# A change to a kernel

A Trainium2 kernel in raw Bass. Each change is traced through the code before it is run; then its result is given, and at the end why.

## The inputs

From the reference program:

~~~python
D_MODEL = 1024
BATCH = 1
SEQ = 256
DEPTH = 1
MEM_LEN = 256
MOBA_HEADS = D_MODEL // 128
MOBA_HEAD_DIM = 64
MOBA_WIDTH = MOBA_HEADS * MOBA_HEAD_DIM
MOBA_BLOCK = 256
MOBA_TOPK = 3
MOBA_Q_CHUNK = 32
GLA_HEADS = 4
GLA_VAL_DIM = (D_MODEL // 2) // GLA_HEADS
GLA_KEY_DIM = GLA_VAL_DIM // 2
GLA_K_WIDTH = GLA_HEADS * GLA_KEY_DIM
GLA_V_WIDTH = GLA_HEADS * GLA_VAL_DIM
GLA_GATE_RANK = 16
GLA_GATE_TEMP = 16.0
GLA_CHUNK = 64
MIX_WIDTH = MOBA_WIDTH + GLA_V_WIDTH
IN_SPLITS = (MOBA_WIDTH, MOBA_WIDTH, MOBA_WIDTH, GLA_K_WIDTH, GLA_K_WIDTH, GLA_V_WIDTH, GLA_V_WIDTH, GLA_GATE_RANK)
IN_WIDTH = 3 * MOBA_WIDTH + 2 * GLA_K_WIDTH + 2 * GLA_V_WIDTH + GLA_GATE_RANK
XATTN_HEADS = 4
XATTN_HEAD_DIM = D_MODEL // XATTN_HEADS
D_FF = 4 * D_MODEL
LN_EPS = 1e-5
RMS_EPS = 1e-6
DEEPNORM_ALPHA = (2.0 * DEPTH) ** 0.25
DEEPNORM_BETA = (8.0 * DEPTH) ** -0.25
kernel_name = "hymba_moba_gla_deepnorm_layer"
_drawn_inputs = setup_inputs
def setup_inputs(seed: int = 0) -> dict:
    key = jax.random.key(seed)
    ks = jax.random.split(key, 32)
    f32 = jnp.float32
    def nrm(k, shape, fan_in, gain=1.0):
        return jax.random.normal(k, shape, f32) * (gain * fan_in ** -0.5)
    L = DEPTH
    b = DEEPNORM_BETA
    in_gains = (1.0, 1.0, b, 1.0, 1.0, b, 1.0, 1.0)
    pieces = [nrm(ks[10 + i], (L, D_MODEL, w), D_MODEL, g) for i, (w, g) in enumerate(zip(IN_SPLITS, in_gains))]
    w_in = jnp.concatenate(pieces, axis=-1)
    xkv = jnp.concatenate([nrm(ks[20], (L, D_MODEL, D_MODEL), D_MODEL), nrm(ks[21], (L, D_MODEL, D_MODEL), D_MODEL, b)], axis=-1)
    return {
        "x": jax.random.normal(ks[0], (BATCH, SEQ, D_MODEL), f32),
        "mem": jax.random.normal(ks[1], (BATCH, MEM_LEN, D_MODEL), f32),
        "w_in": w_in,
        "w_gate_up": nrm(ks[2], (L, GLA_GATE_RANK, GLA_K_WIDTH), GLA_GATE_RANK),
        "b_gate": 0.1 * jax.random.normal(ks[3], (L, GLA_K_WIDTH), f32),
        "gla_norm_g": 1.0 + 0.02 * jax.random.normal(ks[4], (L, GLA_VAL_DIM), f32),
        "w_mix_o": nrm(ks[5], (L, MIX_WIDTH, D_MODEL), MIX_WIDTH, b),
        "ln1_g": 1.0 + 0.02 * jax.random.normal(ks[6], (L, D_MODEL), f32),
        "ln1_b": 0.02 * jax.random.normal(ks[7], (L, D_MODEL), f32),
        "w_xq": nrm(ks[8], (L, D_MODEL, D_MODEL), D_MODEL),
        "w_xkv": xkv,
        "w_xo": nrm(ks[9], (L, D_MODEL, D_MODEL), D_MODEL, b),
        "ln2_g": 1.0 + 0.02 * jax.random.normal(ks[22], (L, D_MODEL), f32),
        "ln2_b": 0.02 * jax.random.normal(ks[23], (L, D_MODEL), f32),
        "w_ff1": nrm(ks[24], (L, D_MODEL, D_FF), D_MODEL, b),
        "w_ff2": nrm(ks[25], (L, D_FF, D_MODEL), D_FF, b),
        "ln3_g": 1.0 + 0.02 * jax.random.normal(ks[26], (L, D_MODEL), f32),
        "ln3_b": 0.02 * jax.random.normal(ks[27], (L, D_MODEL), f32),
    }
def setup_inputs(seed=0):
    import zlib
    import numpy as np
    out = dict(_drawn_inputs(seed))
    spreads = {}
    factors = {'w_gate_up': 2.839,
     'b_gate': 7.089,
     'gla_norm_g': 25.296,
     'ln1_g': 2.716,
     'ln1_b': 2.861,
     'ln2_g': 7.664,
     'ln2_b': 7.863,
     'ln3_g': 7.821,
     'ln3_b': 8.73}
    for name, (base, spread) in spreads.items():
        noise = np.random.default_rng([zlib.crc32(name.encode()), seed]).standard_normal(out[name].shape)
        drawn = base * np.exp(spread * noise) if base else spread * noise
        out[name] = __import__('jax').numpy.asarray(drawn.astype(out[name].dtype))
    for name, factor in factors.items():
        out[name] = (out[name] * factor).astype(out[name].dtype)
    return out
~~~

## The kernel

This version passes the check below. Parts that the changes do not touch are left out, as marked.

~~~python
from contextlib import ExitStack
import numpy as np
import concourse.bass as bass
from concourse import mybir
D = 1024
S = 256
P = 128
HA, DA = 8, 64
HG, DK, DV = 4, 64, 128
CHUNK = 64
RANK = 16
HX, DX = 4, 256
# ... lines 13 to 21 left out
N_CONST = C_MASK + len(LEVELS) * P
# ... lines 23 to 27 left out
S_A = {"A11": 0, "A22": 1, "A12": 2, "S3": 3, "S1": 4, "S2": 5, "S4": 6}
# ... lines 29 to 48 left out
def shape_constants():
# ... lines 50 to 52 left out
    early = (q + CHUNK) % P
# ... lines 54 to 60 left out
CHUNKS = [
# ... lines 62 to 124 left out
def build(nc, x, lead, memT, w_in, w_glr, w_gate_up, b_gate, gla_norm_g, w_mix_o, ln1_g, ln1_b, w_xq, w_xkv,
# ... lines 126 to 131 left out
    with ctx:
        def sb(name, shape, dt=f32):
            return ctx.enter_context(nc.sbuf_tensor(name, shape, dt))
        def sem(name):
            return ctx.enter_context(nc.semaphore(name))
# ... lines 137 to 140 left out
        actA_hi, actA_lo = actA[:, 0], actA[:, 1]
# ... lines 142 to 152 left out
        sums = sb("sums", [P, 2 * HA])
# ... lines 154 to 168 left out
        with ExitStack() as first:
            const = first.enter_context(nc.sbuf_tensor("const", [P, N_CONST], f32))
            probs = first.enter_context(nc.sbuf_tensor("probs", [P, HA * 384], f32))
            probsT = first.enter_context(nc.sbuf_tensor("probsT", [P, HA * 384], f32))
            qk = first.enter_context(nc.sbuf_tensor("qk", [P, 2048], f32))
            values = first.enter_context(nc.sbuf_tensor("values", [P, 2048], f32))
# ... lines 175 to 179 left out
        at = dict(const=0, probs=N_CONST)
        at["probsT"] = at["probs"] + HA * 384
        at["qk"] = at["probsT"] + HA * 384
        at["values"] = at["qk"] + 2048
        at["gla"] = at["values"] + 2048
        at["att"] = at["gla"] + 2560
        at["reset"] = at["att"] + 1536
        at["qkdiag"] = at["reset"] + 512
        def shared(name, a, b):
            return again[:, at[name] + a:at[name] + b]
# ... lines 190 to 193 left out
        lev = [qk[:, 1024 + 512 * b:1536 + 512 * b] for b in range(2)] + [probsT[:, 2048:2560], probsT[:, 2560:3072]]
        va = values[:, 0:1024].rearrange("p (t n) -> p t n", t=2)
# ... lines 196 to 201 left out
        memkT = probs[:, 0:2048].rearrange("p (m s) -> p m s", m=8)
        lng = probs[:, 2048:3072]
        memk_halves = [v.rearrange("p (m h s) -> p m h s", m=2, h=2) for v in
                       (probs[:, 0:1024], probs[:, 1024:2048], values[:, 0:1024])]
        memk_halves.append(probsT[:, 0:2048].rearrange("p (m c h s) -> p m c h s", m=2, c=2, h=2)[:, :, 1])
        memv = probsT[:, 0:2048].rearrange("p (t n) -> p t n", t=2)
        lnb = probsT[:, 2048:3072]
        cprobs = qk[:, :].rearrange("p (h t m) -> p h t m", h=HX, t=2)
        mem_hi_pieces = [shared("att", 0, 512), shared("att", 512, 1024), shared("att", 1024, 1536),
                         shared("reset", 0, 512), shared("qkdiag", 0, 512), shared("gla", 2048, 2560),
                         shared("const", C_DIST, C_DIST + 512), shared("const", C_DIST + 512, C_DIST + 1024)]
        mem_pieces = [memkT[:, 2 * h:2 * h + 2, :].rearrange("p m s -> p (m s)") for h in range(HX)] \
            + [memv[:, m, c * 512:(c + 1) * 512] for c in range(2) for m in range(2)]
        mem_lo_pieces = [shared("probs", 512 * h, 512 * h + 512) for h in range(HX)] \
            + [shared("probsT", m * D + c * 512, m * D + (c + 1) * 512) for c in range(2) for m in range(2)]
        cq_hi, cq_lo = shared("values", 0, 2048).rearrange("p (m s) -> p m s", m=8), actB_lo
        cprobsT_hi = shared("gla", 0, 2048).rearrange("p (h m s) -> p h m s", h=HX, m=2)
        cprobsT_lo = actB_hi[:].rearrange("p (h m) s -> p h m s", h=HX)
        yT_half = qk[:, 0:512].rearrange("p (m s) -> p m s", m=4)
        emptied_by = [v.rearrange("p (b n) -> p b n", b=2) for v in (const[:, 384:1408], probs[:, 2048:3072])]
        emptied = emptied_by[0]
        hidden = [qk[:, 1024 * b:1024 * (b + 1)] for b in range(2)]
        hidden_parts = qk[:, :].rearrange("p (b n) -> p b n", b=2)[:, :, 0:512]\
            .rearrange("p b (m t s) -> p b m t s", m=2, t=2)
        flatB = actB[:].rearrange("p r k s -> p (r k s)")
        blocks = [flatB[:, 0:1792], flatB[:, 1792:3584], shared("probsT", 0, 1792)]
        sums_w = probs[:, 0:2048]
        down_hi = [again[:, at["values"]:at["values"] + 3584], w_hi[:, 0].rearrange("p h n -> p (h n)")[:, 0:3584]]
        down_lo = [again[:, at["values"] + 3584:at["values"] + 7168],
                   w_lo[:, 0].rearrange("p h n -> p (h n)")[:, 0:3584]]
        first_product = emptied[:, 0, :]
        first_and_sixth, with_fifth, with_seventh = [sums_w[:, n * 512:(n + 1) * 512] for n in range(1, 4)]
        rows_difference = with_seventh
        mean_diag, minus_ident = sums_w[:, 0:P], sums_w[:, P:2 * P]
        lev_q = [v[:, at:at + 256].rearrange("p (a s) -> p a s", a=4) for at in (0, 256) for v in (reset, qkdiag)]
        wglr_split = shared("probs", 0, 1024).rearrange("p (k n) -> p k n", k=8)
        wglr_parts = wglr_split.rearrange("p k (r h n) -> p k r h n", r=4, h=2)
        wglr_thrice = wglr[:].unsqueeze(2).to_broadcast([P, 8, 3, RANK])
        pair_words = [v[:, 768 * j:768 * (j + 1)].bitcast(u16) for v in (probs, probsT) for j in range(HA // 2)]
        probs_words, planes = pair_words[0:4], pair_words[4:8]
        def by_word(v):
# ... lines 243 to 248 stand in the diff
        bank_full = [sem(f"bank_full{b}") for b in range(8)]
        bank_free = [sem(f"bank_free{b}") for b in range(8)]
        raw_in = [sem(f"raw_in{r}") for r in range(RAW)]
        hi_done = sem("hi_done")
        lo_done = sem("lo_done")
        early_in = [sem(f"early_in{n}") for n in range(len(EARLY_LOADS))]
        wglr_zeroed, wglr_hi, wglr_lo = map(sem, ("wglr_zeroed", "wglr_hi", "wglr_lo"))
        wgu_hi, wgu_lo, glr_hi = map(sem, ("wgu_hi", "wgu_lo", "glr_hi"))
        early_hi, early_lo, first_x_hi = sem("early_hi"), sem("early_lo"), sem("first_x_hi")
        pool_lo = sem("pool_lo")
        rows_used = sem("rows_used")
        wglr_in, wgu_in, const_in, masks_in = map(sem, ("wglr_in", "wgu_in", "const_in", "masks_in"))
        small_in, x_in = sem("small_in"), sem("x_in")
        ln_in = [sem(f"ln_in{n}") for n in range(3)]
        out_done = sem("out_done")
        dve_link, act_link, pool_link = sem("dve_link"), sem("act_link"), sem("pool_link")
        zabs_done, softplus_done, cum_done = map(sem, ("zabs_done", "softplus_done", "cum_done"))
        masked_done = [sem(f"masked_done{r}") for r in range(2)]
        reset_done, att_zeroed, headsel_done, half_done = map(sem, ("reset_done", "att_zeroed", "headsel_done", "half_done"))
        bias_done, score_done, exp_done, prob_done = map(sem, ("bias_done", "score_done", "exp_done", "prob_done"))
        planes_made, probsT_made = sem("planes_made"), sem("probsT_made")
        turned_in = [sem(f"turned_in{j}") for j in range(HA // 2)]
        mix_hi = sem("mix_hi")
        right_done = sem("right_done")
        cright_done, cq_lo_done = sem("cright_done"), sem("cq_lo_done")
        expr_done, gate_done = sem("expr_done"), sem("gate_done")
        expo_done, decay_done, lev_done, qkdiag_done = map(sem, ("expo_done", "decay_done", "lev_done", "qkdiag_done"))
        ssq_done, meansq_done, rms_done, glao_done = map(sem, ("ssq_done", "meansq_done", "rms_done", "glao_done"))
        var_done, rstd_done, ln_done = map(sem, ("var_done", "rstd_done", "ln_done"))
        seeded = sem("seeded")
        yT_lo = sem("yT_lo")
        xT_hi = sem("xT_hi")
        cneg_done, cexp_done, cprob_done = map(sem, ("cneg_done", "cexp_done", "cprob_done"))
        mem_hi, mem_lo, mem_sum = sem("mem_hi"), sem("mem_lo"), sem("mem_sum")
        cq_hi_done, cT_hi_done = sem("cq_hi_done"), sem("cT_hi_done")
        cross_hi = sem("cross_hi")
        sq_done = sem("sq_done")
        up_hi, up_lo, up_full, up_free = map(sem, ("up_hi", "up_lo", "up_full", "up_free"))
        down_raw_hi, down_raw_lo = sem("down_raw_hi"), sem("down_raw_lo")
        t3_in = [sem(f"t3_in{r}") for r in range(2)]
        t2_made, t1_t4_made, wsum_hi, wsum_lo = map(sem, ("t2_made", "t1_t4_made", "wsum_hi", "wsum_lo"))
# ... lines 290 to 306 left out
        def freed(name):
            return bank_free[FILL[name][0]]
# ... lines 309 to 328 left out
        def early_part(act_part, w_part, k0, k1, a, b):
            if a < S:
                return act_part[:, k0:k1, :]
# ... lines 332 to 338 left out
        def _(sp):
            def chunk_source(c, half):
                name, kind, at = CHUNKS[c]
                w = weights[name]
                if kind == "cols":
                    return w[half * 512:(half + 1) * 512, at:at + 512].rearrange("(a p) n -> p a n", p=P)
                return w[at + half * 256:at + (half + 1) * 256, :].rearrange("(a p) n -> p a n", p=P)
# ... lines 346 to 424 left out
        def _(pool):
# ... lines 426 to 429 left out
            pool.memset(reset[:, :].rearrange("p (c s) -> p c s", s=CHUNK)[:, :, 0:1], 0.0).then_inc(reset_done, 1)
# ... lines 431 to 438 left out
            for h in range(HA):
                pool.tensor_scalar(probsT[:, h * 384:(h + 1) * 384], const[:, C_DIST:C_DIST + 384],
                                   SLOPES[h] * DA ** 0.5, None, ALU.mult).then_inc(bias_done, 1)
# ... lines 442 to 481 left out
            def lo_half(u, half):
                cut = slice(half * 1024, (half + 1) * 1024)
                pool.wait_ge(hi_done, hi_count(u))
                pool.tensor_tensor(w_lo[:, 0, 1, cut], half_view(u)[:, cut], w_hi[:, 0, 1, cut].bitcast(f32),
                                   ALU.subtract).then_inc(pool_lo, 1)
# ... lines 487 to 511 left out
            sl = (slice(None), slice(4, 8), slice(0, P))
            pool.tensor_tensor(actA_lo[sl], yT_half, actA_hi[sl].bitcast(f32), ALU.subtract)\
# ... lines 514 to 527 left out
        def _(act):
            def hi(u, dst, chunk=None):
# ... lines 530 to 536 left out
                act.copy(dst, half_view(u)).then_inc(hi_done, 1)
            def hi_half(c, half):
                hi(unit(c, half), w_hi[:, c % 2, half, :], c)
            def evacuate(name, dst, scale=None):
                b = wait_full(act, name)
                if scale is None:
                    return act.copy(dst, b[:, :]).then_inc(freed(name), 1)
                return act.mul(dst, b[:, :], scale).then_inc(freed(name), 1)
            def right(name):
                b = wait_full(act, name)
                dst, scale = block_home[name]
                if scale is None:
                    act.copy(dst, b[:, S:2 * S]).then_inc(right_done, 1)
                else:
                    act.mul(dst, b[:, S:2 * S], scale).then_inc(right_done, 1)
            act.wait_ge(half_done, 1)
            act.copy(diag[:], minus_half[:])
            for n, k0, k1, a, b in EARLY_CUTS[1:]:
                act.wait_ge(early_in[n], 16)
                act.copy(early_part(actA_hi, w_hi, k0, k1, a, b), early_raw[:, k0:k1, a:b]).then_inc(early_hi, 1)
                if n == WGLR_BEHIND and b == EARLY_ROW:
                    act.wait_ge(wglr_in, 16)
                    act.wait_ge(wglr_zeroed, 1)
                    act.copy(wglr_parts[:, :, 0:3, 0, :], wglr_thrice).then_inc(wglr_hi, 1)
# ... lines 561 to 565 left out
            act.copy(glrT[:], bank[4][0:6 * RANK, 0:S]).then_inc(glr_hi, 1)
# ... lines 567 to 569 left out
            act.copy(wgu_split[:], wgu[:]).then_inc(wgu_hi, 1)
# ... lines 571 to 581 left out
                right(f"qa{m}")
            hi_half(3, 1)
            for m in range(4):
                right(f"ka{m}")
            def exps(h):
                for t, (a, b) in enumerate(((0, P), (P, 3 * P))):
                    if t == 0:
                        act.wait_ge(score_done, h + 1)
                    else:
                        wait_out(act, f"score{h}")
                    v = probs[:, h * 384 + a:h * 384 + b]
                    act.activation(v, v, ACT.Exp, bias=negmax[:, 2 * h + t:2 * h + t + 1], scale=-1.0,
                                   accum_out=sums[:, 2 * h + t:2 * h + t + 1]).then_inc(exp_done, 1)
            def exp_r(t):
                b = wait_full(act, f"rg{t}")
                act.activation(sg[:, t, :], b[:, :], ACT.Exp, scale=-1.0).then_inc(expr_done, 1)
            def join_planes(j):
                act.wait_ge(turned_in[j], 16)
                act.copy(by_word(planes[j]), by_plane(probs_words[j])).then_inc(probsT_made, 1)
            hi_half(4, 0)
            evacuate("va0", va[:, 0, :])
            exps(0)
            exps(1)
            hi_half(4, 1)
            exps(2)
            exps(3)
            evacuate("va1", va[:, 1, :])
            hi_half(5, 0)
            hi_half(5, 1)
            exps(4)
            exps(5)
            exp_r(0)
            exps(6)
            exps(7)
            exp_r(1)
            hi(MEM_UNIT, actB_hi[:].rearrange("p a s -> p (a s)"))
            join_planes(0)
            hi_half(6, 0)
            join_planes(1)
            evacuate("vg0", vg[:, 0, :])
            hi_half(6, 1)
# ... lines 623 to 629 stand in the diff
            def seed(bank_at, t, c):
                act.mul(bank_at[:, :], X[:, t, c * 512:(c + 1) * 512], ALPHA).then_inc(seeded, 1)
            def decay(n):
                act.wait_ge(expo_done, n + 1)
                act.activation(expo[n % 2], expo[n % 2], ACT.Exp, scale=1.0 / GATE_TEMP).then_inc(decay_done, 1)
            def memk(h, m):
                evacuate(f"xk{h}{m}", memk_halves[h][:, m].rearrange("p h s -> p (h s)"))
            decay(0)
            join_planes(2)
            evacuate("vg1", vg[:, 1, :])
            join_planes(3)
            act.wait_ge(probsT_made, 2)
            memk(0, 0)
            decay(1)
            memk(0, 1)
            b = wait_full(act, "diag")
            act.copy(diag[:], b[:, 0:8]).then_inc(freed("diag"), 1)
            hi_half(7, 0)
            hi_half(7, 1)
            mix(0, "pv0")
            mix(1, "pv1")
            decay(2)
            memk(1, 0)
            decay(3)
            memk(1, 1)
            hi_half(8, 0)
            decay(4)
            memk(2, 0)
            hi_half(8, 1)
            memk(2, 1)
            decay(5)
            memk(3, 0)
            decay(6)
            memk(3, 1)
            decay(7)
            act.wait_ge(x_in, 16)
            wait_out(act, "xk21")
            seed(bank[FILL["mo00"][0]], 0, 0)
            hi_half(9, 0)
            evacuate("xv00", memv[:, 0, 0:512])
            for r in range(2):
                b = wait_full(act, f"off{r}")
                act.copy(attoff.rearrange("p (f r) s -> p f r s", r=2)[:, :, r, :],
                         b[:, 0:S].rearrange("p (f s) -> p f s", f=2)).then_inc(freed(f"off{r}"), 1)
# ... lines 674 to 691 left out
            def piece(k, name=None):
# ... lines 693 to 699 left out
                act.copy(mem_hi_pieces[k], src).then_inc(mem_hi, 1)
            def xpose(n, name):
                t, c = divmod(n % 4, 2)
                b = wait_full(act, name)
                act.copy(actA_hi[:, 4 * c:4 * c + 4, t * P:(t + 1) * P],
# ... lines 705 to 715 left out
            def cq_right(h, m):
                b = wait_full(act, f"xq{h}{m}")
                act.copy(cprobs[:, h, m, :], b[:, S:2 * S]).then_inc(cright_done, 1)
            def cq(h):
                for m in range(2):
                    wait_out(act, f"xq{h}{m}")
                act.copy(cq_hi[:, 2 * h:2 * h + 2, :], cprobs[:, h]).then_inc(cq_hi_done, 1)
            def cexps(h):
                act.wait_ge(cneg_done, h + 1)
                b = wait_full(act, f"cs{h}")
                for t in range(2):
# ... lines 727 to 729 left out
                    i.then_inc(cexp_done if t == 0 else freed(f"cs{h}"), 1)
            def cT(h):
                b = wait_full(act, f"cpt{h}")
                act.copy(cprobsT_hi[:, h, :, :].rearrange("p m s -> p (m s)"), b[:, :]).then_inc(cT_hi_done, 1)
            def cross(h):
                b = wait_full(act, f"cpv{h}")
                act.copy(actB_hi[:, 2 * h:2 * h + 2, :], b[:, :].rearrange("p (m s) -> p m s", m=2)).then_inc(cross_hi, 1)
# ... lines 737 to 773 left out
            def up_high(p):
# ... lines 775 to 780 left out
                act.copy(w_hi[:, 1, p % 2, :], half_view(u)).then_inc(up_hi, 1)
            def down_high(q):
# ... lines 783 to 792 left out
                act.copy(down_hi[q % 2][:, 0:2048], half_view(u)).then_inc(down_raw_hi, 1)
            def wsum_high(q):
# ... lines 795 to 804 left out
                act.copy(down_hi[q % 2][:, 2048:3584], sums_w[:, 0:1536]).then_inc(wsum_hi, 1)
            def empty(p, m):
# ... lines 807 to 810 left out
                act.copy(emptied_by[p % 2][:, m], bank[UP_BANK[n] if n < 2 else 7][:, :]).then_inc(up_free, 1)
# ... lines 812 to 818 left out
            def hidden_high(p):
# ... lines 820 to 826 left out
                act.copy(blocks[p % 3][:, 0:width], hidden[p % 2][:, first:first + width]).then_inc(a_hi, 1)
            def first_pieces_high():
                wait_out(act, "ht1")
                act.copy(blocks[0][:, 0:384], hidden[0][:, 128:512]).then_inc(first_a_hi, 1)
            def first_sums_high():
                act.wait_ge(asum_made, 1)
                act.copy(blocks[0][:, 384:896], hidden[0][:, 512:1024]).then_inc(a_hi, 1)
            def first_relu(t):
                wait_full(act, f"hid{t}")
                act.activation(emptied[:, t], bank[FILL[f"hid{t}"][0]][:, :], ACT.Relu).then_inc(freed(f"hid{t}"), 1)
            def seed_product(name, src, scale=ALPHA):
                act.mul(bank[P_BANK[name]][:, :], src, scale).then_inc(seeded, 1)
            def first_hidden(t):
# ... lines 840 to 843 left out
                act.copy(hidden_parts[:, :, :, t, :], b[:, :].rearrange("p (b m s) -> p b m s", b=2, m=2))\
                    .then_inc(freed(f"ht{t}"), 1)
# ... lines 846 to 887 left out
            act.copy(first_product, bank[P_BANK["P1"]][:, :]).then_inc(p1_copied, 1)
# ... lines 889 to 905 left out
        def _(dve):
# ... lines 907 to 911 left out
            def lo(u, dst, hi_part):
                dve.wait_ge(hi_done, hi_count(u))
                dve.tensor_tensor(dst, half_view(u), hi_part.bitcast(f32), ALU.subtract).then_inc(lo_done, 1)
# ... lines 915 to 918 left out
            dve.tensor_copy(actA_hi[:, 0:1, :], early_raw[:, 0:1, 0:S]).then_inc(first_x_hi, 1)
            for n, (load, k0, k1, a, b) in enumerate(EARLY_CUTS):
# ... lines 921 to 924 left out
                dve.tensor_tensor(early_part(actA_lo, w_lo, k0, k1, a, b), early_raw[:, k0:k1, a:b],
                                  early_part(actA_hi, w_hi, k0, k1, a, b).bitcast(f32), ALU.subtract).then_inc(early_lo, 1)
                if load == WGLR_BEHIND and b == EARLY_ROW:
                    dve.wait_ge(wglr_hi, 1)
                    dve.tensor_tensor(wglr_parts[:, :, 0:3, 1, :], wglr_thrice, wglr_parts[:, :, 0:3, 0, :].bitcast(f32),
                                      ALU.subtract).then_inc(wglr_lo, 1)
            def left(name):
                b = wait_full(dve, name)
                dve.wait_ge(right_done, block_order.index(name) + 1)
                dst, scale = block_home[name]
                if scale is None:
                    dve.tensor_tensor(dst, b[:, 0:S], dst, ALU.add).then_inc(freed(name), 1)
                else:
                    dve.scalar_tensor_tensor(dst, b[:, 0:S], scale, dst, ALU.mult, ALU.add).then_inc(freed(name), 1)
            low_rows = slice(2 * RANK, 4 * RANK)
            b = wait_full(dve, "glr")
            dve.wait_ge(glr_hi, 1)
            dve.tensor_tensor(glrT[low_rows, :], b[low_rows, 0:S], glrT[low_rows, :].bitcast(f32), ALU.subtract)\
                .then_inc(freed("glr"), 1)
# ... lines 944 to 946 left out
            low_rows = slice(4 * RANK, 6 * RANK)
            dve.wait_ge(wgu_hi, 1)
            dve.tensor_tensor(wgu_split[low_rows, :], wgu[low_rows, :], wgu_split[low_rows, :].bitcast(f32), ALU.subtract)\
# ... lines 950 to 956 left out
            for f in range(2):
                i = dve.tensor_scalar(zlin[:, f * S:(f + 1) * S], b[:, f * S:(f + 1) * S], bgate[:, f:f + 1], None, ALU.add)
                i.then_inc(freed("z") if f == 1 else dve_link, 1)
# ... lines 960 to 965 left out
            link(dve.scalar_tensor_tensor(zlin, zlin, 0.0, zabs, ALU.min, ALU.subtract))
# ... lines 967 to 974 left out
            def score(h):
                b = wait_full(dve, f"score{h}")
                dve.wait_ge(bias_done, h + 1)
                for t, (a, e) in enumerate(((0, P), (P, 3 * P))):
                    i = dve.tensor_tensor_reduce(
                        out=probs[:, h * 384 + a:h * 384 + e], in0=b[:, a:e],
                        in1=probsT[:, h * 384 + a:h * 384 + e], scale=-DA ** -0.5, scalar=3e38,
                        op0=ALU.add, op1=ALU.min, accum_out=negmax[:, 2 * h + t:2 * h + t + 1])
                    i.then_inc(score_done if t == 0 else freed(f"score{h}"), 1)
            def norm(h):
                dve.wait_ge(exp_done, 2 * h + 2)
                link(dve.reciprocal(rsums[:, 2 * h:2 * h + 2], sums[:, 2 * h:2 * h + 2]))
# ... lines 987 to 999 left out
            def silu(t):
# ... lines 1001 to 1005 left out
                dve.tensor_tensor(v, v, b[:, :], ALU.mult).then_inc(freed(f"rg{t}"), 1)
# ... lines 1007 to 1009 left out
            def exponents(n):
# ... lines 1011 to 1014 left out
                    dve.wait_ge(bank_full[FILL["score7"][0]], FILL["score7"][1] + 1)
                if n < len(LEVELS) and LEVELS[n] < CHUNK:
                    w = LEVELS[n]
                    ev = e.rearrange("p (b c w) -> p b c w", c=2, w=w)
                    cv = c4.rearrange("p (b c w) -> p b c w", c=2, w=w)
                    mid = cv[:, :, 0, w - 1:w].to_broadcast([P, 512 // (2 * w), w])
                    link(dve.tensor_tensor(ev[:, :, 0, :], mid, cv[:, :, 0, :], ALU.subtract))
                    dve.tensor_tensor(ev[:, :, 1, :], cv[:, :, 1, :], mid, ALU.subtract).then_inc(expo_done, 1)
                    return
                ev = e.rearrange("p (f c w) -> p f c w", f=2, c=4)
                cv = c4.rearrange("p (f c w) -> p f c w", f=2, c=4)
                def last(c):
                    return cv[:, :, c, CHUNK - 1:CHUNK].to_broadcast([P, 2, CHUNK])
                if n < len(LEVELS):
                    for c in (0, 2):
                        link(dve.tensor_tensor(ev[:, :, c, :], last(c), cv[:, :, c, :], ALU.subtract))
                    link(dve.tensor_copy(ev[:, :, 1, :], cv[:, :, 1, :]))
                    dve.tensor_copy(ev[:, :, 3, :], cv[:, :, 3, :]).then_inc(expo_done, 1)
                else:
                    link(dve.tensor_tensor(ev[:, :, 0, :], last(0), cv[:, :, 0, :], ALU.subtract))
                    link(dve.tensor_tensor(ev[:, :, 0, :], ev[:, :, 0, :], last(1), ALU.add))
                    link(dve.tensor_tensor(ev[:, :, 1, :], last(1), cv[:, :, 1, :], ALU.subtract))
                    link(dve.tensor_copy(ev[:, :, 2, :], cv[:, :, 2, :]))
                    dve.tensor_tensor(ev[:, :, 3, :], cv[:, :, 3, :], last(2), ALU.add).then_inc(expo_done, 1)
            def masked(n):
                w = LEVELS[n]
                own = slice(0, P if w < CHUNK else CHUNK)
                for r, name in enumerate((f"lv{n // 2}", f"lw{n // 2}")):
                    b = wait_full(dve, name)
                    if n == 0:
                        dve.wait_ge(masks_in, 16)
                        dve.wait_ge(att_zeroed, 1)
                    elif n % 2 == 1:
                        dve.wait_ge(masked_done[r], n // 2 + 1)
                    else:
                        wait_out(dve, f"lv{n // 2 - 1}" if r == 0 else f"lw{n // 2 - 1}")
                    i = dve.copy_predicated(
                        att[own, 0:1024].rearrange("p (a r b c w) -> p r a b c w", a=4, r=2, c=2, w=w)[:, r, :, :, 1, :],
                        level_mask(n)[own, :].rearrange("p (b c w) -> p b c w", c=2, w=w)[:, :, 1, :]
                        .unsqueeze(1).to_broadcast([own.stop, 4, 64 // w, w]),
                        b[own, 256 * (n % 2):256 * (n % 2) + 256].rearrange("p (a b w) -> p a b w", a=4, w=w))
                    whole = n % 2 == 1 or n == len(LEVELS) - 1
# ... lines 1057 to 1065 stand in the diff
            lo(MEM_UNIT, actB_lo[:].rearrange(flat), actB_hi[:].rearrange(flat))
            exponents(0)
            lo_half(6, 0)
            lo_half(6, 1)
            exponents(1)
            exponents(2)
            lo_half(7, 0)
            mix(0, "pv0")
            mix(1, "pv1")
            exponents(3)
            lo_half(7, 1)
            masked(0)
            exponents(4)
            masked(1)
            lo_half(8, 0)
            exponents(5)
            lo_half(8, 1)
            exponents(6)
            exponents(7)
            for n in range(2, 6):
                masked(n)
            silu(1)
            masked(6)
            lo_half(9, 0)
            lo_half(9, 1)
            def memk_sum(h):
                wait_out(dve, f"xk{h}1")
                parts = [(0, 1), (1, 2)] if h == 0 else [(0, 2)]
                for a, b in parts:
                    v = memk_halves[h][:, a:b]
                    i = dve.tensor_tensor(memkT[:, 2 * h + a:2 * h + b, :], v[:, :, 0, :], v[:, :, 1, :], ALU.add)
                    if b < 2:
                        link(i)
                i.then_inc(mem_sum, 1)
            memk_sum(0)
            dve.wait_ge(mem_sum, 1)
            memk_sum(1)
            wait_out(dve, "diag")
            b1 = FILL["av1"]
            dve.wait_ge(bank_full[b1[0]], b1[1] + 1)
            for t in range(2):
                b = bank[FILL[f"av{t}"][0]]
                for h in range(HG):
# ... lines 1109 to 1111 left out
                    i.then_inc(dve_link if h < HG - 1 else freed(f"av{t}"), 1)
# ... lines 1113 to 1139 left out
            def normalize(n, t, banks):
# ... lines 1141 to 1144 left out
                cols = [slice(c * 512, (c + 1) * 512) for c in range(2)]
                kept = [X[:, t, c] if n == 0 else b[:, :] for c, (b, _, _) in zip(cols, banks)]
                for v, c, (b, _, free) in zip(kept, cols, banks):
                    dve.scalar_tensor_tensor(v, b[:, :], mv[:, n, t, 0:1], lng[:, c],
                                             ALU.subtract, ALU.mult).then_inc(free, 1)
# ... lines 1150 to 1158 left out
            def front_banks(t, name):
                return [(bank[FILL[f"{name}{t}{c}"][0]],
                         (bank_full[FILL[f"{name}{t}{c}"][0]], FILL[f"{name}{t}{c}"][1] + 1),
                         freed(f"{name}{t}{c}")) for c in range(2)]
            def xpose(n, name):
# ... lines 1164 to 1166 left out
                sl = (slice(None), slice(4 * c, 4 * c + 4), slice(t * P, (t + 1) * P))
                dve.tensor_tensor(actA_lo[sl], b[:, :].rearrange("p (m s) -> p m s", m=4),
                                  actA_hi[sl].bitcast(f32), ALU.subtract).then_inc(freed(name), 1)
# ... lines 1170 to 1177 left out
            def piece(k, name=None):
                src = mem_pieces[k] if name is None else wait_full(dve, name)[:, :]
                dve.wait_ge(mem_hi, k + 1)
                dve.tensor_tensor(mem_lo_pieces[k], src, mem_hi_pieces[k].bitcast(f32), ALU.subtract)\
                    .then_inc(mem_lo if name is None else freed(name), 1)
            def cq_left(h, m):
# ... lines 1184 to 1186 left out
                dve.tensor_tensor(v, b[:, 0:S], v, ALU.add).then_inc(freed(f"xq{h}{m}"), 1)
            def cq(h):
                sl = (slice(None), slice(2 * h, 2 * h + 2), slice(None))
                dve.wait_ge(cq_hi_done, h + 1)
                dve.tensor_tensor(cq_lo[sl], cprobs[:, h], cq_hi[sl].bitcast(f32), ALU.subtract)\
                    .then_inc(cq_lo_done, 1)
            def cT(h):
                b = wait_full(dve, f"cpt{h}")
                dve.wait_ge(cT_hi_done, h + 1)
                dve.tensor_tensor(cprobsT_lo[:, h], b[:, :].rearrange("p (m s) -> p m s", m=2),
                                  cprobsT_hi[:, h].bitcast(f32), ALU.subtract).then_inc(freed(f"cpt{h}"), 1)
# ... lines 1198 to 1213 left out
            def cross(h):
                b = wait_full(dve, f"cpv{h}")
                dve.wait_ge(cross_hi, h + 1)
                dve.tensor_tensor(actB_lo[:, 2 * h:2 * h + 2, :], b[:, :].rearrange("p (m s) -> p m s", m=2),
                                  actB_hi[:, 2 * h:2 * h + 2, :].bitcast(f32), ALU.subtract)\
                    .then_inc(freed(f"cpv{h}"), 1)
            def t2_sum(q):
# ... lines 1221 to 1226 left out
                dve.tensor_tensor(sums_w[:, 0:512], w[:, 1536:2048], w[:, 0:512], ALU.subtract).then_inc(t2_made, 1)
            def t1_t4_sums(q):
                r, w = s_rank(q), half_view(ff_unit("down", q))
                dve.wait_ge(t2_made, r + 1)
                dve.tensor_tensor(sums_w[:, 512:1536].rearrange("p (b n) -> p b n", b=2),
                                  sums_w[:, 0:512].unsqueeze(1).to_broadcast([P, 2, 512]),
                                  w[:, 512:1536].rearrange("p (b n) -> p b n", b=2), ALU.subtract).then_inc(t1_t4_made, 1)
# ... lines 1234 to 1272 left out
            def up_low(p):
                dve.wait_ge(up_hi, p - 1)
                dve.tensor_tensor(w_lo[:, 1, p % 2, :], half_view(ff_unit("up", p)),
                                  w_hi[:, 1, p % 2, :].bitcast(f32), ALU.subtract).then_inc(up_lo, 1)
            def down_low(q):
                dve.wait_ge(down_raw_hi, q + 1)
                dve.tensor_tensor(down_lo[q % 2][:, 0:2048], half_view(ff_unit("down", q)),
                                  down_hi[q % 2][:, 0:2048].bitcast(f32), ALU.subtract).then_inc(down_raw_lo, 1)
            def hidden_piece(q, n):
                return hidden[q % 2][:, n * P:(n + 1) * P]
            def s3_s1_sums(q):
# ... lines 1284 to 1288 left out
                dve.tensor_tensor(v[:, 512:768].rearrange("p (m s) -> p m s", m=2),
                                  hidden_piece(q, 0).unsqueeze(1).to_broadcast([P, 2, P]),
                                  v[:, 128:384].rearrange("p (m s) -> p m s", m=2), ALU.subtract).then_inc(s3_s1_made, 1)
            def s2_sum(q):
                dve.wait_ge(s3_s1_made, q + 1)
                dve.tensor_tensor(hidden_piece(q, 6), hidden_piece(q, 1), hidden_piece(q, 5), ALU.subtract).then_inc(s2_made, 1)
            def s4_sum(q):
                dve.wait_ge(s2_made, q + 1)
                dve.tensor_tensor(hidden_piece(q, 7), hidden_piece(q, 3), hidden_piece(q, 6), ALU.subtract).then_inc(asum_made, 1)
            def wsum_low(q):
# ... lines 1299 to 1302 left out
                dve.tensor_tensor(down_lo[q % 2][:, 2048:3584], sums_w[:, 0:1536],
                                  down_hi[q % 2][:, 2048:3584].bitcast(f32), ALU.subtract).then_inc(wsum_lo, 1)
# ... lines 1305 to 1309 left out
            def hidden_low(p):
                first, width = 512 - N_RAW_A[KINDS[p]] * P, N_A[KINDS[p]] * P
                dve.wait_ge(a_hi, p + 1)
                dve.tensor_tensor(blocks[p % 3][:, 896:896 + width], hidden[p % 2][:, first:first + width],
                                  blocks[p % 3][:, 0:width].bitcast(f32), ALU.subtract).then_inc(a_lo, 1)
            def first_up_low(half):
                dve.wait_ge(up_hi, 1)
                cut = slice(half * 1024, (half + 1) * 1024)
                i = dve.tensor_tensor(w_lo[:, 1, 0, cut], half_view(ff_unit("up", 2))[:, cut],
                                      w_hi[:, 1, 0, cut].bitcast(f32), ALU.subtract)
# ... lines 1320 to 1326 left out
            def first_pieces_low():
                dve.wait_ge(first_a_hi, 1)
                dve.tensor_tensor(blocks[0][:, 896:1280], hidden[0][:, 128:512], blocks[0][:, 0:384].bitcast(f32),
                                  ALU.subtract).then_inc(first_a_lo, 1)
            def first_sums_low():
                dve.wait_ge(a_hi, 1)
                dve.tensor_tensor(blocks[0][:, 1280:1792], hidden[0][:, 512:1024], blocks[0][:, 384:896].bitcast(f32),
                                  ALU.subtract).then_inc(a_lo, 1)
# ... lines 1335 to 1350 left out
            dve.tensor_tensor(rows_difference, X[:, 1, 0:512], X[:, 0, 0:512], ALU.subtract).then_inc(difference_made, 1)
# ... lines 1352 to 1399 left out
            def centred(t, a, b, name):
                v = bank[P_BANK[name]][:, a % 512:a % 512 + b - a]
                dve.scalar_tensor_tensor(v, v, mv[:, 2, t, 0:1], ln3_rows[:, a:b],
                                         ALU.subtract, ALU.mult).then_inc(corner_mid, 1)
# ... lines 1404 to 1415 left out
            dve.tensor_tensor(b, with_seventh, b, ALU.subtract).then_inc(corner_done, 1)
# ... lines 1417 to 1435 left out
        def _(pe):
# ... lines 1437 to 1443 left out
            def three(dst, stat, mov, start, stop, on=False):
                pe.matmul(dst, stat[0], mov[0], start=start, stop=False, skip_group_check=on)
                pe.matmul(dst, stat[0], mov[1], start=False, stop=False, skip_group_check=on)
                return pe.matmul(dst, stat[1], mov[0], start=False, stop=stop, skip_group_check=on)
            def turn(dst, src, first):
                return pe.matmul(dst, src, ident, start=first, stop=True, is_transpose=True, skip_group_check=True)
# ... lines 1450 to 1453 left out
            A, B = (actA_hi, actA_lo), (actB_hi, actB_lo)
# ... lines 1455 to 1485 left out
            def high(c, dst, k, m, act=actA):
                pe.matmul(dst[:, :].rearrange("p (h s) -> p h s", h=2), weight(c, k, m * P, (m + 1) * P)[0],
                          act[:, :, k, :], start=k == 0, stop=False, skip_group_check=True)
            def low(c, dst, k, m, act=actA):
                return pe.matmul(dst[:, S:2 * S], weight(c, k, m * P, (m + 1) * P)[1], act[:, 0, k, :],
# ... lines 1491 to 1494 left out
            def low_rank(a):
                pe.wait_ge(wglr_lo, 1)
                pe.wait_ge(early_lo, early_count(a + 4, S))
                for k in range(a, a + 4):
                    pe.matmul(b[:, 0:S], wglr_split[:, k, :], actA_hi[:, k, :], start=k == 0, stop=False)
                    i = pe.matmul(b[:, 0:S], wglr_split[:, k, :], actA_lo[:, k, :], start=False, stop=k == 7)
# ... lines 1501 to 1503 left out
            for m in range(4):
                if m % 2 == 0:
                    pe.wait_ge(early_hi, early_count(1, EARLY_ROW if m else S + 256) - 1)
                pe.matmul(banks[m][:, 0:S], weight(0, 0, m * P, (m + 1) * P)[0], actA_hi[:, 0, :],
                          start=True, stop=False, skip_group_check=True)
            pe.wait_ge(early_lo, early_count(1, S))
            for m in range(4):
                pe.matmul(banks[m][:, S:2 * S], weight(0, 0, m * P, (m + 1) * P)[0], actA_lo[:, 0, :],
# ... lines 1512 to 1565 left out
            def scores(pair):
                names = [f"score{2 * pair + r}" for r in range(2)]
                banks = [begin(name) for name in names]
                for c, at, first, keys in ((0, 64, 0, 128), (1, 0, 0, 64), (1, 192, P, 256), (0, 128, P, 192)):
                    for r in range(2):
                        own = slice(64 * r, 64 * r + 64)
                        i = pe.matmul(banks[r][64 * c:64 * c + 64, first:first + keys], qaT[own, pair, at:at + 64],
                                      kaT[own, pair, 0:keys], start=True, stop=True)
                        if at == 128:
# ... lines 1575 to 1585 left out
            def level(n):
# ... lines 1587 to 1590 left out
                for a in range(4):
                    t, f = divmod(a, 2)
                    for c in range(2 if LEVELS[n] < CHUNK else 1):
                        for r in range(2):
                            own, at = slice(64 * r, 64 * r + 64), f * S + t * P + 64 * c
                            i = pe.matmul(banks[r][64 * c:64 * c + 64, half + a * 64:half + (a + 1) * 64],
                                          lev[n % 4][own, at:at + 64], lev_q[n % 4][own, 2 * f + t, :], start=True, stop=True)
                            if a == 3 and c == 1 and (n % 2 == 1 or n == len(LEVELS) - 1):
                                i.then_inc(full(names[r]), 1)
            wait_lo(pe, MEM_UNIT)
            def off():
                pe.wait_ge(lev_done, 2 * len(LEVELS) + 2)
                banks = [begin("off0"), begin("off1")]
                for f in range(2):
                    for r in range(2):
                        v = lev[3][64 * r:64 * r + 64, f * S:(f + 1) * S]
                        for c in range(2):
                            own = slice(64 * c, 64 * c + 64)
                            i = pe.matmul(banks[r][own, f * P:(f + 1) * P], v[:, own], v[:, P:S], start=True, stop=True)
                        if f == 1:
                            i.then_inc(full(f"off{r}"), 1)
            def memory_keys(h, m):
                c, at = 6 + h // 2, 2 * (h % 2) + m
                b = begin(f"xk{h}{m}")
                for k in range(8):
                    if at == 0 and k % 4 == 0:
                        wait_hi(unit(c, k // 4))
                    high(c, b, k, at, actB)
                for k in range(8):
                    if at == 0 and k % 4 == 0:
                        wait_lo(pe, unit(c, k // 4))
                    i = low(c, b, k, at, actB)
                i.then_inc(full(f"xk{h}{m}"), 1)
            two_blocks(6, 0, ["xk00", "xk01"], actB)
            for name in ["va0", "va1"]:
                wait_out(pe, name)
            b = begin("diag")
            pe.wait_ge(qkdiag_done, 1)
            pe.wait_ge(headsel_done, 2)
            for t in range(2):
                for f in range(2):
                    k = 4 * t + 2 * f
                    for c in range(2):
                        at = f * S + t * P + 64 * c
                        i = pe.matmul(b[64 * c:64 * c + 64, k:k + 2], qkdiag[:, at:at + 64], headsel[:],
                                      start=True, stop=True)
            i.then_inc(full("diag"), 1)
            pe.wait_ge(probsT_made, HA // 2)
            for n in range(2):
                b = begin(f"pv{n}")
# ... lines 1641 to 1649 stand in the diff
            level(0)
            level(1)
            two_blocks(6, 2, ["xk10", "xk11"], actB)
            memory_keys(2, 0)
            memory_keys(2, 1)
            memory_keys(3, 0)
            memory_keys(3, 1)
            for n in range(2, 6):
                level(n)
            tokens(8, 0, B, "xv00")
            level(6)
            off()
            tokens(8, 1, B, "xv01")
            for name in ("vg0", "vg1", "off0", "off1", "lv3", "lw3"):
                wait_out(pe, name)
            for t in range(2):
                b = begin(f"av{t}")
                for h in range(HG):
                    c = slice(h * DV, (h + 1) * DV)
                    if t == 1:
                        pe.matmul(b[:, c], attoff[:, h, :], vg[:, 0, c], start=True, stop=False)
                    i = pe.matmul(b[:, c], attT[:, t, h, :], vg[:, t, c], start=t == 0, stop=True)
                i.then_inc(full(f"av{t}"), 1)
            mo = ["mo00", "mo01", "mo10", "mo11"]
            wait_out(pe, "pv0")
            wait_out(pe, "pv1")
            def transpose_gla():
                for t in range(2):
                    b = begin(f"gt{t}")
                    pe.wait_ge(glao_done, 4 * t + 4)
                    for h in range(HG):
                        i = pe.transpose(b[:, h * P:(h + 1) * P], vg[:, t, h * DV:(h + 1) * DV], ident)
                    i.then_inc(full(f"gt{t}"), 1)
            rows(9, 0, A, mo, 0, 0, between={(3, 0): transpose_gla})
            wait_out(pe, "gt0")
            wait_out(pe, "gt1")
            rows(10, 1, A, mo, 4, 0)
            def transpose_x(n, t, name, halves=(0, 1)):
                for c in halves:
                    b = begin(f"{name}{t}{c}")
                    pe.wait_ge(ln_done, 4 * n + 2 * t + c + 1)
# ... lines 1691 to 1714 left out
            def cvalues(h):
                b = begin(f"cpv{h}")
                wait_out(pe, f"cpt{h}")
                for d in range(2):
                    for m in range(2):
                        k, at = 4 + 2 * (h // 2) + m, h % 2 * DX + d * P
                        i = three(b[:, d * S:(d + 1) * S],
                                  [v[:, at:at + P] for v in (mem_hi_pieces[k], mem_lo_pieces[k])],
# ... lines 1723 to 1763 left out
            def up_block(p, m, between=None):
# ... lines 1765 to 1778 left out
                for k in range(8):
                    if m == 0 and k == 0:
                        pe.wait_ge(up_lo, p - 1)
                    i = pe.matmul(b[:, S:2 * S], lo[:, k, m * P:(m + 1) * P], actA_hi[:, k, :],
                                  start=False, stop=k == 7, skip_group_check=True)
                i.then_inc(up_full, 1)
            def operands(q, a, b):
                at = S_A[a]
# ... lines 1787 to 1796 left out
                cut_a, cut_b = slice(at * P, (at + 1) * P), slice(at_b * 512, (at_b + 1) * 512)
# ... lines 1798 to 1883 left out
~~~

## The check

Each version is built for the chip and then run in the instruction-level simulator with its race detector on. The run must end, and the outputs must be finite and agree with the reference within bounds. A version can fail by a data race, a semaphore race, a deadlock, NaN or inf, wrong values, a read of memory that it has not written, or a refusal by the build. The simulator fills memory that was never written with NaN and refuses most reads of bytes that still belong to an earlier tile. The race detector takes semaphore waits and drains, with what follows from them, as order. Queue order serves between TensorE's matmuls and transposes, except in the row-tile case below; on another engine it does not order a compute instruction's write after an earlier compute instruction's read, whatever the distance. It also counts as data races, when nothing orders them, two engines on one PSUM bank and 32-partition quadrant, reads included; two matmuls from different row tiles of one tiling mode into one bank and quadrant; and two Pool instructions in which different Q7 cores both read or both write the same 16 partitions, the cores being counted from each operand's start partition. A wait on an engine's compute instruction covers its earlier compute instructions. Most reads of SBUF or PSUM bytes last written under another tensor's name are refused, padding included.

## Change 1, to the kernel above

~~~diff
--- before.py
+++ after.py
@@ -243,6 +243,12 @@
             return v.rearrange("p (h n x) -> p h x n", h=2, x=2)
         def by_plane(v):
             return v.rearrange("p (h x n) -> p h x n", h=2, x=2)
+        def in_order(act_part, n):
+            v = act_part[:, 2 * n:2 * n + 2, :]
+            return [v[:, :, 0:P].rearrange("p m (h s) -> p m h s", h=2), v[:, :, P:S]]
+        def in_bank(b):
+            v = b[:, :].rearrange("p (m s) -> p m s", m=2)
+            return [v[:, :, 0:P].rearrange("p m (h s) -> p m h s", h=2)[:, :, ::-1, :], v[:, :, P:S]]
         def level_mask(n):
             return const[:, C_MASK + n * P:C_MASK + (n + 1) * P].bitcast(i32)
         bank = [ctx.enter_context(nc.psum_tensor(f"bank{b}", [P, 512], f32)) for b in range(8)]
@@ -623,7 +629,10 @@
             def mix(n, name):
                 b = wait_full(act, name)
                 if name.startswith("pv"):
-                    dst = actA_hi[:, 2 * n:2 * n + 2, :]
+                    parts, sums = in_order(actA_hi, n), in_bank(b)
+                    act.copy(parts[0], sums[0]).then_inc(mix_hi, 1)
+                    act.copy(parts[1], sums[1]).then_inc(mix_hi, 1)
+                    return
                 else:
                     dst = actA_hi[:, 4:8, (n - 2) * P:(n - 1) * P]
                 act.copy(dst, b[:, :].rearrange("p (m s) -> p m s", m=dst.shape[1])).then_inc(mix_hi, 1)
@@ -1057,9 +1066,15 @@
                     i.then_inc(freed(name) if whole else masked_done[r], 1)
             def mix(n, name):
                 b = wait_full(dve, name)
-                dve.wait_ge(mix_hi, n + 1)
-                sl = (slice(None), slice(2 * n, 2 * n + 2), slice(None)) if n < 2 else \
-                    (slice(None), slice(4, 8), slice((n - 2) * P, (n - 1) * P))
+                if n < 2:
+                    parts, his, sums = in_order(actA_lo, n), in_order(actA_hi, n), in_bank(b)
+                    for t in range(2):
+                        dve.wait_ge(mix_hi, 2 * n + t + 1)
+                        i = dve.tensor_tensor(parts[t], sums[t], his[t].bitcast(f32), ALU.subtract)
+                    i.then_inc(freed(name), 1)
+                    return
+                dve.wait_ge(mix_hi, n + 3)
+                sl = (slice(None), slice(4, 8), slice((n - 2) * P, (n - 1) * P))
                 hi_part = actA_hi[sl]
                 dve.tensor_tensor(actA_lo[sl], b[:, :].rearrange("p (m s) -> p m s", m=hi_part.shape[1]),
                                   hi_part.bitcast(f32), ALU.subtract).then_inc(freed(name), 1)
@@ -1641,9 +1656,8 @@
                 for h in range(4 * n, 4 * n + 4):
                     r = slice(64 * (h % 2), 64 * (h % 2) + 64)
                     c = (h // 2 - 2 * n) * S
-                    for to, at, end in ((c + CHUNK, 0, CHUNK), (c, CHUNK, P), (c + P, P, S)):
-                        pe.matmul(b[r, to:to + end - at], va[:, 0, h * DA:(h + 1) * DA],
-                                  probsT[:, h * 384 + at:h * 384 + end], start=True, stop=at < P)
+                    pe.matmul(b[r, c:c + S], va[:, 0, h * DA:(h + 1) * DA], probsT[:, h * 384:h * 384 + S],
+                              start=True, stop=False)
                     i = pe.matmul(b[r, c + P:c + S], va[:, 1, h * DA:(h + 1) * DA],
                                   probsT[:, h * 384 + S:h * 384 + 384], start=False, stop=True)
                 i.then_inc(full(f"pv{n}"), 1)
~~~

### Trace

1. The hunks, in order.
- Hunk 1 adds `in_order` (SBUF views of `actA_hi`/`actA_lo`, rows 2n..2n+1, split at column P) and `in_bank` (PSUM views split the same way, the first with its two 64-column halves reversed).
- Hunk 2: ScalarE `mix` for "pv" issues two copies, each incrementing `mix_hi`.
- Hunk 3: VectorE `mix` for n<2 issues two subtracts with waits `2n+t+1`, and `freed` sits on the last. For n≥2 the wait becomes `n + 3`.
- Hunk 4: three `start=True` matmuls per head become one of 256 columns with `start=True, stop=False`. The accumulating matmul stays.

2. Shapes of the views. P=128, S=256, and CHUNK=64.
`in_order`: `v` is [128,2,256]. Part 0 is [128,2,2,64] and part 1 is [128,2,128].
`in_bank`: 512 columns become [128,2,256]. Part 0 is [128,2,2,64] with h reversed and part 1 is [128,2,128]. The shapes agree pairwise.
The reversed view starts at column 64, steps −64 in h, +256 in m and +1 innermost. It reaches columns 0..127 and 256..383, all inside the bank row. Dim 0 is unchanged, so the partitions come from it alone. The Trainium skill, "SBUF — State Buffer", reports a measured backwards step in a later dimension for a VectorE SBUF read. For a backwards step on a PSUM read the Trainium skill does not say. The printed lines show no refusal: three free dimensions, fp32, element-aligned start.

3. Does the swap land the same values as before?
Old code, c=0:
- bank columns 64..127 took probsT 0..63.
- bank columns 0..63 took probsT 64..127.
- bank columns 128..255 took probsT 128..255.

The old copy was straight, so `actA_hi` column j<64 held the product of probsT column 64+j.
New code: bank column j takes probsT column j for j in 0..255. The copy maps destination h=0 (columns 0..63) to source h=1 (bank 64..127, probsT 64..127), and destination h=1 to probsT 0..63. Columns 128..255 are straight. The destination contents are identical. The stationary operand `va[:, 0, h*DA:(h+1)*DA]` is the same in all three old matmuls, so merging them changes no product.

4. PSUM accumulation, run by hand.
n=0:
- h=0: r=0..63, c=0. The start matmul writes 0..255, then the second adds onto 128..255.
- h=1: r=64..127, c=0.
- h=2: r=0..63, c=256. It writes 256..511 and adds onto 384..511.
- h=3: r=64..127, c=256.

n=1: h=4 gives c=(2−2)·256=0, and h=7 gives c=(3−2)·256=256, r=64..127.
The Trainium skill, "PSUM — Partial Sum Buffer", states that a first matmul clears the written-bits of its bank over the quadrants it writes, not the data, and then sets the bits of the columns it writes. For h=0 the bits of 128..255 are set by the start matmul directly in front of the adding one, so it adds. Does h=2's start harm h=0? It clears bits over partitions 0..63 after h=0's last matmul in program order, and that page gives matmuls start and completion in program order. The data in 0..255 stays, and nothing adds there later.
The output is 256 fp32 columns, within one bank. All matmuls contract over 128 partitions, so only one row tile is involved.
Columns c..c+127 now never get a `stop=True` of their own. The group's last matmul carries stop on c+128..c+255 only. The same page says the last flag has no observable effect on hardware. Neither matmul passes `skip_group_check`. The pair opens with start, continues inside the range it opened and closes with stop before the next start on those partitions. The group check is not printed. This is a residual risk, not a fault shown by the code.

5. Bytes read by the merged matmul. `probsT[:, h*384 : h*384+256]` is the union of the three old ranges 0..64, 64..128 and 128..256. The wait `pe.wait_ge(probsT_made, HA // 2)` = 4 still precedes the loop, and `join_planes` 0..3 make those four increments. No new byte is read.

6. Counting `mix_hi`. ScalarE: `mix(0,"pv0")` raises it to 1, then 2. `mix(1,"pv1")` raises it to 3, then 4. The two "gt" mixes give 5 and 6.
VectorE waits:
- n=0: t=0 waits 1, t=1 waits 2.
- n=1: waits 3, then 4.
- n=2: `n + 3` = 5.
- n=3: 6.

Each value equals the count after the copy that wrote the `his` part being read. Can different increments meet one wait? All increments come from ScalarE, whose queue is strict FIFO, each attached to its copy, so each value has one source. No other printed line waits on `mix_hi`. The calls for n=2,3 lie in lines left out.

7. Two engines on one bank. In the old code VectorE waited for `mix_hi` ≥ n+1, which meant ScalarE's single read of the whole bank had completed before VectorE read it.
Now for n=0: ScalarE issues copy 0 (reads bank pv0 columns 0..127 and 256..383, all 128 partitions), then copy 1 (reads columns 128..255 and 384..511, all 128 partitions).
VectorE at t=0 runs `dve.wait_ge(mix_hi, 1)` and then reads `sums[0]` from the same bank. Value 1 covers copy 0 only. Is copy 1 ordered against that subtract?
- Before it: the subtract waits on `wait_full(dve, "pv0")`, a TensorE increment, and on `mix_hi` ≥ 1. Earlier VectorE waits refer to work issued ahead of `mix(0)` on ScalarE, such as `hi_half(7, 0)`. Nothing there follows copy 1.
- After it: between `act.copy(parts[0], sums[0])` and `act.copy(parts[1], sums[1])` ScalarE has no wait at all.

So copy 1 and the t=0 subtract are unordered in both directions. The columns are disjoint, but the Trainium skill, "PSUM — Partial Sum Buffer", states that two engines on one bank and quadrant collide, read against read included, even on disjoint columns. The check counts exactly this as a data race. Both instructions span all four quadrants of bank pv0. The same holds at n=1, with the wait for 3 against the copy that raises 4. The finding is a PSUM bank conflict that does not depend on the schedule.

8. Remaining accesses.
- The t=1 subtract waits for 2 (or 4), after both copies. It writes `actA_lo` columns 128..255, disjoint from t=0's 0..127, so the VectorE neighbours share no written bytes.
- `freed(name)` sits on t=1. A wait on it covers t=0 as an earlier VectorE instruction, and both copies through `mix_hi`. The count stays one per bank, so `wait_out(pe, "pv0")` and `wait_out(pe, "pv1")` still guard the reads of `A`.
- Each subtract has one PSUM input and one SBUF input, which is legal.
- The two copies write the same `actA_hi` bytes as the old single copy, under the same name and behind the same `wait_full`.
- No wait was removed with the three matmuls. No new wait can go unmet, so no deadlock arises.

9. Weighing. Values, accumulation, counts and coverage all close. A refusal over the reversed PSUM view or the partial stop would come earlier, but no printed line shows one. The unordered pair of step 7 is certain: ScalarE's second copy and VectorE's first subtract both read bank pv0 with no wait between them. The forecast is a data race, reported at `mix(0, "pv0")`.

Verdict before the run: it fails with a data race (chance of passing: 5 in 100).

### Result

The version failed with a data race.

~~~text
PsumBankConflict: PSUM bank conflict (core 0): DVE READ(bank6) and the earlier Activation READ(bank6) both use PSUM bank 6, partitions 0-31, and nothing orders them: the earlier instruction is Activation instruction #84 and engine DVE is only synchronized with Activation instructions through #83.
Prior Instruction I-557 : ACT TensorCopy out=[dt.float32r@actA_set+128:[[4096, 128], [256, 2], [1, 128]]] in=[dt.float32@bank6_set+128:[[512, 128], [256, 2], [1, 128]]]  update:S[mix_hi]++1
Current Instruction I-1383 : DVE TensorTensor wait:S[mix_hi]>=1 out=[dt.float32r@actA_set+2048:[[4096, 128], [256, 2], [1, 128]]] in=[dt.float32@bank6_set+64:[[512, 128], [256, 2], [-64, 2], [1, 64]], dt.float32@actA_set:[[4096, 128], [256, 2], [1, 128]]] op=AluOpType.subtract 
~~~

## Trying a fix

Step 7 of the trace found this: in bank6, Activation instruction #84 (I-557, output actA_set+128) is the second copy, and DVE's I-1383 with mix_hi>=1 is the first subtract, synchronized through #83. Both subtracts must follow both copies.

~~~diff
--- before.py
+++ after.py
@@ -1069,6 +1069,6 @@
                 if n < 2:
                     parts, his, sums = in_order(actA_lo, n), in_order(actA_hi, n), in_bank(b)
+                    dve.wait_ge(mix_hi, 2 * n + 2)
                     for t in range(2):
-                        dve.wait_ge(mix_hi, 2 * n + t + 1)
                         i = dve.tensor_tensor(parts[t], sums[t], his[t].bitcast(f32), ALU.subtract)
                     i.then_inc(freed(name), 1)
~~~

Waits for 2 and 4 cover both ScalarE copies of their bank before either VectorE subtract reads it. All increments stay, so the later waits for 5 and 6 still match, and ScalarE needs nothing from these subtracts between its copies, so no deadlock follows. The run already passed the build and the pv0 matmuls. What remains is a left-out wait on mix_hi with an old count, or a wrong value. Chance of passing: 90 in 100.

The patched version passed the check.

The run confirms that waits for 2 and 4 in front of the loop end the conflict, and shows no second fault; the patched version was not run on a chip. "Both subtracts must follow both copies" is too strong: what was missing is an order, either way, between the second copy and the first subtract. The patch cures the fault and gives up only the overlap of those two bank reads. Both copies and both subtracts of the change stay.

## Why change 1 failed

The deciding rule is in the check and in the Trainium skill, "PSUM — Partial Sum Buffer": two engines must not access one bank and quadrant at once, reads included, even on disjoint columns. Before the change one copy read the whole bank, and the wait for `n + 1` put VectorE behind it. A chip would be harmed too when the two reads overlap in time (not run): that page reports error status 1004 and mostly wrong data for colliding readers.

The trace in hindsight. Step 7 decided it, and its finding holds. Steps 2 and 4 left two matters open, the reversed PSUM view and the partial `stop`. Both versions built, and the patched version passed with them, which settles the builder and the simulator, not the chip. Step 4 rested on the unprinted group check, step 6 on the left-out calls for n=2,3, and step 7 partly on left-out VectorE lines. The conflict at n=1 (wait 3 against the copy raising 4) is not shown by a run; the patched version waits for 4 there.

To carry over. When one engine's access to a PSUM bank is split into several instructions and a second engine accesses the same bank and quadrants, check that each access of the second engine is ordered, either way, against every piece, even where the columns are disjoint and both only read. A wait for the count of the last piece in front of the second engine's first access is one way.
